# A change to a kernel

A Trainium2 kernel in Tile for eight cores. Each change is traced through the code before it is run; then its result is given, and at the end why.

## The inputs

From the reference program:

~~~python
D_MODEL = 2048
BATCH = 1
SEQ = 512
DEPTH = 2
N_META = 16
BLOCK = 128
PAD_FRONT = BLOCK - N_META
REAL_START = BLOCK
RMS_EPS = 1e-6
NEG_INF = -1e30
LOG_FLOOR = 1e-30
HA = 4
DK_A = 128
DV_A = 128
A_WIDTH = HA * DV_A
CHUNK_A = 16
HB = 16
KVH_B = 2
DH_B = 64
B_WIDTH = HB * DH_B
WINDOW = 128
ROPE_THETA = 10000.0
POOL_WINDOWS = (2, 4, 8, 16)
NG_C = 4
CG_C = 128
C_WIDTH = NG_C * CG_C
MIX_WIDTH = A_WIDTH + B_WIDTH + C_WIDTH
IN_SIZES = (HA * DK_A, HA * DK_A, A_WIDTH, A_WIDTH,
            B_WIDTH, KVH_B * DH_B, KVH_B * DH_B, B_WIDTH,
            C_WIDTH, C_WIDTH)
IN_COLS = sum(IN_SIZES)
kernel_name = "hymba_hgrn2_swa_pool_hybrid"
_drawn_inputs = setup_float32
def setup_float32(seed: int = 0) -> dict:
    key = jax.random.key(0)
    ks = jax.random.split(key, 12)
    f32 = jnp.float32
    return {
        "x": jax.random.normal(ks[0], (BATCH, SEQ, D_MODEL), f32),
        "meta_tokens": jax.random.normal(ks[1], (N_META, D_MODEL), f32),
        "lb_logits": 0.5 * jax.random.normal(ks[2], (DEPTH, HA * DK_A), f32),
        "norm_g": 1.0 + 0.02 * jax.random.normal(ks[3], (DEPTH, D_MODEL), f32),
        "w_in": jax.random.normal(ks[4], (DEPTH, D_MODEL, IN_COLS), f32) * D_MODEL ** -0.5,
        "q_norm_g": 1.0 + 0.02 * jax.random.normal(ks[5], (DEPTH, DH_B), f32),
        "k_norm_g": 1.0 + 0.02 * jax.random.normal(ks[6], (DEPTH, DH_B), f32),
        "attn_sinks": 0.5 * jax.random.normal(ks[7], (DEPTH, HB), f32),
        "hgrn_norm_g": 1.0 + 0.02 * jax.random.normal(ks[8], (DEPTH, DV_A), f32),
        "pool_w": jax.random.normal(ks[9], (DEPTH, NG_C, CG_C, CG_C), f32) * CG_C ** -0.5,
        "pool_scale": 1.0 + 0.02 * jax.random.normal(ks[10], (DEPTH, C_WIDTH), f32),
        "w_out": jax.random.normal(ks[11], (DEPTH, MIX_WIDTH, D_MODEL), f32) * MIX_WIDTH ** -0.5,
    }
def setup_float32(seed=0):
    import zlib
    import numpy as np
    out = dict(_drawn_inputs(seed))
    spreads = {}
    factors = {'lb_logits': 3.598,
     'norm_g': 3.665,
     'q_norm_g': 8.0,
     'k_norm_g': 8.0,
     'attn_sinks': 8.0,
     'hgrn_norm_g': 7.446,
     'pool_scale': 8.0}
    for name, (base, spread) in spreads.items():
        noise = np.random.default_rng([zlib.crc32(name.encode()), seed]).standard_normal(out[name].shape)
        drawn = base * np.exp(spread * noise) if base else spread * noise
        out[name] = __import__('jax').numpy.asarray(drawn.astype(out[name].dtype))
    for name, factor in factors.items():
        out[name] = (out[name] * factor).astype(out[name].dtype)
    return out
def setup_inputs():
    return {k: jnp.asarray(v).astype(jnp.bfloat16) for k, v in setup_float32(0).items()}
~~~

## The kernel

This version passes the check below. Parts that the changes do not touch are left out, as marked.

~~~python
import ml_dtypes
import numpy as np
import concourse.bass as bass
from concourse import mybir
BF = mybir.dt.bfloat16
F32 = mybir.dt.float32
ACT = mybir.ActivationFunctionType
OP = mybir.AluOpType
D = 2048
NM = 16
NT = 528
TS = [272, 256]
T0 = [0, 272]
EPS = 1e-6
FLOOR = 1e-30
NEG = -1e30
WINDOWS = (2, 4, 8, 16)
def input_shard_spec():
    return {"w_out": (None, None, ("core_a", "core_b", "hbm"))}
def _constants():
    bf = ml_dtypes.bfloat16
    c = {}
    c["ident"] = np.eye(128, dtype=np.float32).astype(bf)
    j = np.arange(128)[:, None]
    i = np.arange(128)[None, :]
# ... lines 26 to 62 left out
def kernel(tc, ins, outs):
    nc = tc.nc
    V, S, PE, G = nc.vector, nc.scalar, nc.tensor, nc.gpsimd
# ... lines 66 to 68 left out
    S.preload_act_table_set("natural_log_exp_and_others")
    pool_cm = tc.sbuf_pool(name="per", bufs=1)
    P = pool_cm.__enter__()
    inl_cache = {}
    def inl(name):
        if name not in inl_cache:
            inl_cache[name] = nc.inline_tensor(np.ascontiguousarray(cst[name]), name="c_" + name)
        return inl_cache[name]
    def ptile(shape, dt, name):
        return P.tile(shape, dt, name=name)
    rmix = [[ptile([128, 16, TS[h]], BF, f"rmix{h}") for h in range(2)]] * 2
    xT = [ptile([128, 16, TS[h]], BF, f"xT{h}") for h in range(2)]
    hT1 = xT
    win = [[ptile([128, 16, 128], BF, f"win{l}_{j}") for j in range(6)] for l in range(2)]
    def flat(t):
        return t[:].rearrange("p a b -> p (a b)")
    rss = [ptile([8, TS[h]], F32, f"rss{h}") for h in range(2)]
    gat = [flat(win[0][b]).rearrange("p (r f) -> p r f", r=8) for b in range(4)]
    shared = [t[:] for t in rmix[0]] + [t[:] for t in hT1] + [t[:] for t in rss] + gat
    xm = flat(win[1][4])[0:16]
    xb = [flat(win[1][b]) for b in range(2)]
    ident = ptile([128, 128], BF, "ident")
    nc.scalar.dma_start(out=ident[:], in_=inl("ident")[:])
    rowg = ptile([32, 128], BF, "rowg")
    nc.scalar.dma_start(out=rowg[:], in_=ins["norm_g"].rearrange("l (k p) -> (l k) p", p=128))
    nc.sync.dma_start(out=xm, in_=ins["meta_tokens"][:, :])
    for b in range(2):
        nc.sync.dma_start(out=xb[b], in_=ins["x"][0, b * 128:(b + 1) * 128, :])
    ones_f = ptile([128, 128], F32, "ones_f")
    V.memset(ones_f[:], 1.0)
    ones_b = ptile([128, 128], BF, "ones_b")
    V.memset(ones_b[:], 1.0)
    epsb = ptile([128, 1], F32, "epsb")
    V.memset(epsb[:], EPS)
    wout = [ptile([128, 16, 256], BF, f"wout{l}") for l in range(2)]
    rows = ptile([6, 128], BF, "rows")
    cosT = ptile([128, NT], F32, "cosT")
    sinT = ptile([128, NT], F32, "sinT")
    rotb = ptile([128, 128], BF, "rotb")
    bones = ptile([128, 128], BF, "bones")
    amask = ptile([128, 272], BF, "amask")
    xo = ptile([128, 4, 256], BF, "xo")
    xom = ptile([16, 256], BF, "xom")
    h0 = [ptile([128, 2, TS[h]], BF, f"h0{h}") for h in range(2)]
    h1b = [ptile([128, 2, TS[h]], BF, f"h1b{h}") for h in range(2)]
    def arm(role, cc):
        isA = role == "A"
        r = pid % 4
        nh = 1 if isA else 3
        w_r = [ins["w_in"][l].rearrange("(k p) c -> p k c", p=128) for l in range(2)]
        kv2 = (r // 2) * 64
        if isA:
            cols = [[(512 + r * 128, 128)], [(r * 128, 128)], [(1024 + r * 128, 128)],
                    [(2048 + r * 256, 64), (3072 + kv2, 64)], [(3328 + r * 256, 64), (3200 + kv2, 64)],
# ... lines 123 to 127 left out
        def load_w(l, j):
            o = 0
            for c, n in cols[j]:
                nc.sync.dma_start(out=win[l][j][:, :, o:o + n], in_=w_r[l][:, :, bass.ds(c, n)])
                o += n
        with tc.sbuf_pool(name="arm" + role, bufs=1) as A1, \
                tc.sbuf_pool(name="wk" + role, bufs=2) as W2, \
                tc.psum_pool(name="pj" + role, bufs=2) as PJ, \
                tc.psum_pool(name="pb" + role, bufs=2) as PB:
            sq_ = nc.scalar
            if isA:
                sq_.dma_start(out=rows[0:2, :], in_=ins["lb_logits"][:, bass.ds(r * 128, 128)])
                sq_.dma_start(out=rows[2:4, :], in_=ins["hgrn_norm_g"][:, :])
# ... lines 141 to 149 left out
            gsr = A1.tile([2, 128], BF, name="gsr")
            sinkb = A1.tile([128, 2, nh], BF, name="sinkb")
            h_lo = r * 4 if isA else r * 4 + 1
            sq_.dma_start(out=gsr[:], in_=ins["norm_g"][1:2, bass.ds(co, 256)].rearrange("a (c p) -> (a c) p", p=128))
            ld = nc.sync.dma_start
# ... lines 155 to 168 left out
            if isA:
                lvl = A1.tile([128, 8, 128], BF, name="lvl")
                ld(out=lvl[:], in_=inl("lvl").rearrange("p (n i) -> p n i", n=8))
            else:
                band = A1.tile([128, 400], BF, name="band")
                pw = A1.tile([128, 2, 128], BF, name="pw")
# ... lines 175 to 183 left out
            psg = PB.tile([128, 32], BF, name="psg", tag="mi")
            PE.transpose(psg[:], rowg[:], ident[0:32, 0:32])
            gam = A1.tile([128, 32], F32, name="gam")
            V.tensor_copy(gam[:], psg[:])
            prm = A1.tile([128, 6], F32, name="prm")
            def params():
                psr = PB.tile([128, 6], BF, name="psr", tag="mi")
                PE.transpose(psr[:], rows[:], ident[0:6, 0:6])
                V.tensor_copy(prm[:], psr[:])
            def gcol(l, k):
                return gam[:, l * 16 + k:l * 16 + k + 1]
            nsink = A1.tile([128, 2, nh], F32, name="nsink")
            psink = A1.tile([128, 2, nh], F32, name="psink")
            lb = A1.tile([128, 8], F32, name="lb") if isA else None
            gqs = [4] if isA else [0, 2]
            rotg = [[A1.tile([128, 128], BF, name=f"rotg{l}{t}") for t in range(len(gqs))] for l in range(2)]
            gsel = A1.tile([128, 2], F32, name="gsel")
            def setup2():
                params()
                for l in range(2):
                    for t, c in enumerate(gqs):
                        V.tensor_scalar(out=rotg[l][t][:], in0=rotb[:], scalar1=prm[:, c + l:c + l + 1], scalar2=None, op0=OP.mult)
                V.tensor_scalar(out=nsink[:], in0=sinkb[:], scalar1=-1.0, scalar2=None, op0=OP.mult)
                V.tensor_copy(psink[:], sinkb[:])
                if isA:
                    V.tensor_tensor(out=lb[:, 0:1], in0=prm[:, 0:1], in1=prm[:, 1:2], op=OP.max)
                    V.tensor_scalar(out=lb[:, 1:3], in0=prm[:, 0:2], scalar1=lb[:, 0:1], scalar2=None, op0=OP.subtract)
                    S.activation(out=lb[:, 1:3], in_=lb[:, 1:3], func=ACT.Exp)
                    V.tensor_tensor(out=lb[:, 0:1], in0=lb[:, 1:2], in1=lb[:, 2:3], op=OP.add)
                    V.reciprocal(out=lb[:, 0:1], in_=lb[:, 0:1])
                    V.tensor_tensor(out=lb[:, 3:4], in0=lb[:, 2:3], in1=lb[:, 0:1], op=OP.mult)
                    V.tensor_scalar(out=lb[:, 4:5], in0=lb[:, 3:4], scalar1=-1.0, scalar2=1.0, op0=OP.mult, op1=OP.add)
                    V.tensor_scalar(out=lb[:, 5:6], in0=lb[:, 3:4], scalar1=-1.0, scalar2=None, op0=OP.add)
                    V.tensor_scalar(out=lb[:, 6:7], in0=lb[:, 3:4], scalar1=-1.0, scalar2=FLOOR, op0=OP.mult, op1=OP.add)
                pg = PB.tile([128, 2], BF, name="pg", tag="mi")
                PE.transpose(pg[:], gsr[:], ident[0:2, 0:2])
                V.tensor_copy(gsel[:], pg[:])
            hasLo = True
            hasHi = not isA
            kz, vz = [], []
            for l in range(2):
                kz.append([None, None])
                vz.append([None, None])
                for s in range(2):
                    if (s == 1 and not hasHi):
                        continue
                    kt = A1.tile([128, NT], BF, name=f"kz{l}{s}")
                    vt = A1.tile([128, 5, 128], BF, name=f"vz{l}{s}")
                    G.memset(kt[64 * (1 - s):64 * (1 - s) + 64, :], 0.0)
                    G.memset(vt[:], 0.0)
                    kz[l][s] = kt
                    vz[l][s] = vt
            NPB = 4
            pbuf = [A1.tile([128, 384], BF, name=f"pbuf{i}") for i in range(NPB)]
# ... lines 238 to 240 left out
            rs = [[A1.tile([128, TS[h]], F32, name=f"rs{l}{h}") for h in range(2)] for l in range(2)]
            def xprep(h):
                blocks = [(xm, 16, 0), (xb[0], 128, 16), (xb[1], 128, 144)] if h == 0 else [(xb2[0], 128, 0), (xb2[1], 128, 128)]
                T = TS[h]
                for k in range(16):
                    tag = ("mi", "po", "big")[k % 3]
                    pt = PB.tile([128, T], BF, name="pxt", tag=tag)
                    for t, n, o in blocks:
                        PE.transpose(pt[:, o:o + n], t[:, k * 128:(k + 1) * 128], ident[0:n, 0:n])
                    if k % 3 != 2:
                        V.tensor_scalar(out=xT[h][:, k, :], in0=pt[:], scalar1=gcol(0, k), scalar2=None, op0=OP.mult)
                    else:
                        S.activation(out=xT[h][:, k, :], in_=pt[:], func=ACT.Copy, scale=gcol(0, k))
                    yield 0.3
            def xss(h):
                blocks = [(xm, 16, 0), (xb[0], 128, 16), (xb[1], 128, 144)] if h == 0 else [(xb2[0], 128, 0), (xb2[1], 128, 128)]
                T = TS[h]
                dgs = []
                for t, n, o in blocks:
                    ss = W2.tile([128, 1], F32, name="ss0", bufs=3)
                    if n == 16:
                        V.tensor_tensor_reduce(out=flat(win[1][4])[64:80], in0=t, in1=t, op0=OP.mult, op1=OP.add, scale=1.0,
                                               scalar=0.0, accum_out=ss[0:n, :])
                    else:
                        S.activation(out=flat(win[1][5])[0:n, :], in_=t, func=ACT.Square, accum_out=ss[0:n, :])
                    S.activation(out=ss[0:n, :], in_=ss[0:n, :], func=ACT.Ln, scale=1.0 / D, bias=epsb[0:n, :])
                    S.activation(out=ss[0:n, :], in_=ss[0:n, :], func=ACT.Exp, scale=-0.5)
                    dg = W2.tile([128, 128], F32, name="dg", bufs=3)
                    dgs.append(dg)
                    V.tensor_scalar(out=dg[0:n, 0:n], in0=ident[0:n, 0:n], scalar1=ss[0:n, :], scalar2=None, op0=OP.mult)
                yield 0
                prs = PB.tile([128, T], F32, name="prs", tag="big")
                for (t, n, o), dg in zip(blocks, dgs):
                    PE.matmul(prs[:, o:o + n], lhsT=ones_f[0:n, :], rhs=dg[0:n, 0:n], start=True, stop=True)
                V.tensor_copy(rs[0][h][:], prs[:])
                yield 0
            def hown(h):
                blocks = [(xom[:, :], 16, 0), (xo[:, 0, :], 128, 16), (xo[:, 1, :], 128, 144)] if h == 0 else \
                    [(xo[:, 2, :], 128, 0), (xo[:, 3, :], 128, 128)]
                for c in range(2):
                    pt = PB.tile([128, TS[h]], BF, name="pxo", tag="mi")
                    for t, n, o in blocks:
                        PE.transpose(pt[:, o:o + n], t[:, c * 128:(c + 1) * 128], ident[0:n, 0:n])
                    S.activation(out=h0[h][:, c, :], in_=pt[:], func=ACT.Copy)
            def rs1(h):
                prs = PB.tile([128, TS[h]], F32, name="prs1", tag="big")
                PE.matmul(prs[:], lhsT=ones_f[0:8, :], rhs=rss[h][:], start=True, stop=True)
                S.activation(out=rs[1][h][:], in_=prs[:], func=ACT.Ln, scale=1.0 / D, bias=epsb[:])
                S.activation(out=rs[1][h][:], in_=rs[1][h][:], func=ACT.Exp, scale=-0.5)
            class Fill:
                def __init__(self):
                    self.q = []
                    self.credit = 0.0
                def add(self, *gs):
                    self.q += gs
                def step(self):
                    while self.q:
                        try:
                            return next(self.q[0])
                        except StopIteration:
                            self.q.pop(0)
                    return None
                def pull(self, us):
                    self.credit = min(self.credit, 0.0) + us
                    while self.credit > 0:
                        c = self.step()
                        if c is None:
                            break
                        self.credit -= c
                def until(self, key):
                    while key not in done:
                        assert self.step() is not None, key
                def run(self, g):
                    for c in g:
                        if c:
                            self.pull(c)
                def drain(self):
                    while self.step() is not None:
                        pass
            fill = Fill()
            done = set()
            def proj(l, h, j, dst):
                src = (xT if l == 0 else hT1)[h]
                ps = PJ.tile([128, TS[h]], F32, name="pj", tag="pj")
                order = list(range(16)) if l == 0 else list(range(0, 16, 2)) + list(range(1, 16, 2))
                for i, k in enumerate(order):
                    PE.matmul(ps[:], lhsT=win[l][j][:, k, :], rhs=src[:, k, :], start=(i == 0), stop=(i == 15))
                    if i < 15:
                        yield 0.13
                V.tensor_tensor(out=dst, in0=ps[:], in1=rs[l][h][:], op=OP.mult)
                done.add((l, h, j))
                yield 0.13
            def sigm(x, T, n, name, full=None):
                if full is not None:
                    et = W2.tile([128, T], F32, name=name, bufs=1)
                    e = et[64:128, :]
                    S.activation(out=e, in_=x, func=ACT.Exp, scale=-1.0)
                    V.tensor_scalar(out=e, in0=e, scalar1=1e18, scalar2=None, op0=OP.min)
                    S.activation(out=e, in_=e, func=ACT.Ln, bias=1.0)
                    S.activation(out=e, in_=e, func=ACT.Exp, scale=-1.0)
                    return et
                e = W2.tile(x.shape, F32, name=name)
                S.activation(out=e[:], in_=x, func=ACT.Exp, scale=-1.0)
                V.tensor_scalar(out=e[:], in0=e[:], scalar1=1e18, scalar2=None, op0=OP.min)
                S.activation(out=e[:], in_=e[:], func=ACT.Ln, bias=1.0)
                S.activation(out=e[:], in_=e[:], func=ACT.Exp, scale=-1.0)
                return e
            def ropenorm(l, h, ti, qs):
                T = TS[h]
                o = T0[h]
                sq = W2.tile([128, T], BF, name="rsq")
                S.activation(out=sq[:], in_=qs, func=ACT.Square)
                pss = PB.tile([128, T], F32, name="pss", tag="big")
                yield 0.6
                PE.matmul(pss[:], lhsT=bones[:], rhs=sq[:], start=True, stop=True)
                rst = W2.tile([128, T], F32, name="rst")
                S.activation(out=rst[:], in_=pss[:], func=ACT.Ln, scale=1.0 / 64, bias=epsb[:])
                S.activation(out=rst[:], in_=rst[:], func=ACT.Exp, scale=-0.5)
                prt = PB.tile([128, T], F32, name="prt", tag="big")
                PE.matmul(prt[:], lhsT=rotg[l][ti][:], rhs=qs, start=True, stop=True)
                t1 = W2.tile([128, T], F32, name="t1")
                t2 = W2.tile([128, T], F32, name="t2")
                V.tensor_tensor(out=t2[:], in0=prt[:], in1=sinT[:, o:o + T], op=OP.mult)
                V.scalar_tensor_tensor(out=t1[:], in0=qs, scalar=prm[:, gqs[ti] + l:gqs[ti] + l + 1],
                                       in1=cosT[:, o:o + T], op0=OP.mult, op1=OP.mult)
                V.tensor_tensor(out=t1[:], in0=t1[:], in1=t2[:], op=OP.add)
                yield 1.6
                return t1, rst
            def vprep(l, h, gv):
                vo = 64 if isA else 0
                blks = [(0, 16, 0), (1, 128, 16), (2, 128, 144)] if h == 0 else [(3, 128, 0), (4, 128, 128)]
                for b, n, o in blks:
                    pt = PB.tile([128, 128], BF, name="pvt", tag="mi")
                    PE.transpose(pt[0:n, :], gv[:, o:o + n], ident[:])
                    for s in range(2):
                        if vz[l][s] is not None:
                            S.activation(out=vz[l][s][0:n, b, 64 * s:64 * s + 64], in_=pt[0:n, vo:vo + 64], func=ACT.Copy)
            def attend(l, h, heads, dsts):
# ... lines 379 to 386 left out
                for grp in groups:
# ... lines 388 to 390 left out
                    mx = W2.tile([128, n], F32, name="mx")
                    den = W2.tile([128, n], F32, name="den")
                    es = W2.tile([128, n], F32, name="es")
                    per = n // len(heads)
                    sts = []
                    for i, (b, (qh, side, hi, di)) in enumerate(grp):
                        kk = kz[l][side]
                        ps = PB.tile([128, 272], F32, name="pS", tag="big")
# ... lines 399 to 411 left out
                        st = W2.tile([128, 272], F32, name="sS", bufs=2 if isA else 4)
# ... lines 413 to 419 left out
                    def v3(t):
                        return t[0:nq, :].rearrange("p (a b) -> p a b", b=per)
# ... lines 422 to 434 left out
                    for i in sorted(range(n), key=lambda x: grp[x][0]):
# ... lines 436 to 441 left out
                        pt = PB.tile([128, 3, 128], BF, name="pPT", tag="mi")
                        pT = W2.tile([128, 3, 128], BF, name="pT")
# ... lines 444 to 466 left out
            st_f = [A1.tile([128, 128], F32, name=f"stf{i}") for i in range(2)] if isA else None
            stcnt = [0]
            def hgrn_front(l, h, zqg):
                T = TS[h]
                fill.until((l, h, 0))
                rz = sigm(zqg[:, 0, :], T, 1, "rz")
                yield 0.5
                fill.until((l, h, 1))
                rq = sigm(zqg[:, 1, :], T, 1, "rq")
                yield 1.5
                o16 = 16 if h == 0 else 0
                X = W2.tile([128, 2, T], F32, name="X", bufs=1)
                f = W2.tile([128, T], F32, name="f", bufs=1)
                if l == 0:
                    V.tensor_scalar(out=f[:], in0=rz[:], scalar1=FLOOR, scalar2=None, op0=OP.max)
                    V.tensor_scalar(out=X[:, 0, :], in0=rz[:], scalar1=-1.0, scalar2=1.0, op0=OP.mult, op1=OP.add)
                else:
                    V.tensor_scalar(out=f[:], in0=rz[:], scalar1=lb[:, 4:5], scalar2=lb[:, 6:7], op0=OP.mult, op1=OP.max)
                    V.tensor_scalar(out=f[:], in0=f[:], scalar1=lb[:, 3:4], scalar2=None, op0=OP.add)
                    V.tensor_scalar(out=X[:, 0, :], in0=rz[:], scalar1=lb[:, 5:6], scalar2=lb[:, 4:5], op0=OP.mult, op1=OP.add)
                qf = W2.tile([128, T], F32, name="qf", bufs=1)
                V.tensor_tensor(out=qf[:], in0=zqg[:, 1, :], in1=rq[:], op=OP.mult)
                kq = W2.tile([128, 2, T], BF, name="hkq")
                S.activation(out=kq[:, 0, :], in_=X[:, 0, :], func=ACT.Copy)
                S.activation(out=kq[:, 1, :], in_=qf[:], func=ACT.Copy)
                V.tensor_tensor(out=X[:, 1, :], in0=qf[:], in1=f[:], op=OP.mult)
                Wl = [W2.tile([128, T], BF, name=f"Wl{s}") for s in range(7)]
                tot = f
                xa = X[:]
                for s in range(7):
                    n = 1 << s
                    if s < 4 or h == 1:
                        off, B, toff = 0, T // (2 * n), 0
                    else:
                        off, B, toff = 16, 256 // (2 * n), (16 >> s)
                    sel = bass.AP(tensor=xa.tensor, offset=xa.offset + off,
                                  ap=[list(xa.ap[0]), [2 * n, B], [T + n, 2], [1, n]])
                    V.tensor_copy(Wl[s][:, off:off + 2 * n * B].rearrange("p (b s n) -> p b s n", b=B, s=2), sel)
                    ta = tot[:]
                    tsw = bass.AP(tensor=ta.tensor, offset=ta.offset + toff + 1,
                                  ap=[list(ta.ap[0]), [2, B], [-1, 2], [0, n]])
                    V.tensor_tensor(out=sel, in0=sel, in1=tsw, op=OP.mult)
                    ntot = W2.tile([128, T >> (s + 1)], F32, name=f"tot{s}")
                    nb = T >> (s + 1) if (s < 4 or h == 1) else B
                    noff = 0 if (s < 4 or h == 1) else (16 >> (s + 1))
                    pr = tot[:, toff:toff + 2 * nb].rearrange("p (b s) -> p b s", s=2)
                    V.tensor_tensor(out=ntot[:, noff:noff + nb], in0=pr[:, :, 0], in1=pr[:, :, 1], op=OP.mult)
                    if h == 0 and s == 3:
                        tot16 = ntot
                    tot = ntot
                    yield 0.75
                dec = W2.tile([128, 2, T], BF, name="dec")
                S.activation(out=dec[:], in_=X[:], func=ACT.Copy)
                return kq, Wl, dec, tot
            def hgrn_back(l, h, fr, zqg, vS, dst):
                T = TS[h]
                kq, Wl, dec, tot = fr
                chunks = [(0, 16), (16, 128), (144, 128)] if h == 0 else [(0, 128), (128, 128)]
                po = PB.tile([128, T], F32, name="po", tag="po", bufs=2)
                for ci, (o, n) in enumerate(chunks):
                    meta = n == 16
                    first = meta
                    nlev = 5 if meta else 8
                    pvk = PB.tile([128, 2, 128], BF, name="pvk", tag="mi")
                    PE.transpose(pvk[0:n, 0, :], vS[:, o:o + n], ident[:])
                    PE.transpose(pvk[0:n, 1, :], dec[:, 0, o:o + n], ident[:])
                    yield 0.2
                    vk = W2.tile([128, 2, 128], BF, name="vk")
                    S.activation(out=vk[0:n], in_=pvk[0:n], func=ACT.Copy)
                    am = W2.tile([128, 8, 128], BF, name="am")
                    for hf in range(2):
                        pa = PB.tile([128, 4, 128], F32, name="pa", tag="big")
                        lv = [x for x in range(4 * hf, 4 * hf + 4) if x < nlev]
                        for x in lv:
                            if x == 0:
                                PE.matmul(pa[0:n, 0, 0:n], lhsT=kq[:, 0, o:o + n], rhs=kq[:, 1, o:o + n], start=True, stop=True)
                            else:
                                w = Wl[x - 1][:, o:o + n]
                                PE.matmul(pa[0:n, x - 4 * hf, 0:n], lhsT=w, rhs=w, start=True, stop=True)
                        V.tensor_tensor(out=am[0:n, lv[0]:lv[-1] + 1, 0:n], in0=pa[0:n, 0:len(lv), 0:n],
                                        in1=lvl[0:n, lv[0]:lv[-1] + 1, 0:n], op=OP.mult)
                        yield 0.5
                    if not first:
                        stb = W2.tile([128, 128], BF, name="stb")
                        S.activation(out=stb[:], in_=st_f[stcnt[0] % 2][:], func=ACT.Copy)
                        PE.matmul(po[:, o:o + n], lhsT=stb[:], rhs=dec[:, 1, o:o + n], start=True, stop=False)
                    for x in range(nlev):
                        PE.matmul(po[:, o:o + n], lhsT=vk[0:n, 0, :], rhs=am[0:n, x, 0:n],
                                  start=(first and x == 0), stop=(x == nlev - 1))
                    if not (h == 1 and ci == 1):
                        pst = PB.tile([128, 128], F32, name="pst", tag="mi")
                        PE.matmul(pst[:], lhsT=vk[0:n, 1, :], rhs=vk[0:n, 0, :], start=True, stop=True)
                        if first:
                            V.tensor_copy(st_f[stcnt[0] % 2][:], pst[:])
                        else:
                            tot128 = tot[:, (ci - 1 if h == 0 else ci):(ci if h == 0 else ci + 1)]
                            new = st_f[(stcnt[0] + 1) % 2]
                            V.scalar_tensor_tensor(out=new[:], in0=st_f[stcnt[0] % 2][:], scalar=tot128, in1=pst[:],
                                                   op0=OP.mult, op1=OP.add)
                            stcnt[0] += 1
                fill.until((l, h, 5))
                rg = sigm(zqg[:, 2, :], T, 1, "rz")
                gate = W2.tile([128, T], F32, name="gate", bufs=1)
                V.tensor_tensor(out=gate[:], in0=zqg[:, 2, :], in1=rg[:], op=OP.mult)
                sq = W2.tile([128, T], BF, name="osq", bufs=1)
                S.activation(out=sq[:], in_=po[:], func=ACT.Square)
                yield 0.6
                pss = PB.tile([128, T], F32, name="poss", tag="big")
                PE.matmul(pss[:], lhsT=ones_b[:], rhs=sq[:], start=True, stop=True)
                rst = W2.tile([128, T], F32, name="orst", bufs=1)
                S.activation(out=rst[:], in_=pss[:], func=ACT.Ln, scale=1.0 / 128, bias=epsb[:])
                S.activation(out=rst[:], in_=rst[:], func=ACT.Exp, scale=-0.5)
                G.tensor_tensor(out=gate[:], in0=gate[:], in1=rst[:], op=OP.mult)
                V.scalar_tensor_tensor(out=dst, in0=po[:], scalar=prm[:, 2 + l:3 + l], in1=gate[:], op0=OP.mult, op1=OP.mult)
            sems = cc.sems
            mixed = {}
            def projA(l, h, d):
                T = TS[h]
                d["zqg"] = W2.tile([128, 3, T], F32, name="zqg")
                gs = [proj(l, h, t, d["zqg"][:, t, :]) for t in range(2)]
                for nm, j in (("vS", 2), ("qk", 3), ("gv", 4)):
                    d[nm] = W2.tile([128, T], BF, name=nm)
                    gs.append(proj(l, h, j, d[nm][:]))
                gs.append(proj(l, h, 5, d["zqg"][:, 2, :]))
                return gs
            def mixA(l, h, d):
                T = TS[h]
                o = T0[h]
                qk, gv, zqg, vS = d["qk"], d["gv"], d["zqg"], d["vS"]
                fr = yield from hgrn_front(l, h, zqg)
                fill.until((l, h, 3))
                t1, rst = yield from ropenorm(l, h, 0, qk[:])
                qh = W2.tile([128, T], BF, name="qh")
                V.tensor_tensor(out=qh[:], in0=t1[:], in1=rst[:], op=OP.mult)
                V.tensor_copy(kz[l][0][0:64, o:o + T], qh[64:128, :])
                fill.until((l, h, 4))
                vprep(l, h, gv)
                gr = sigm(gv[:], T, 1, "gr")
                gg = W2.tile([128, T], F32, name="gg", bufs=1)
                V.tensor_tensor(out=gg[0:64], in0=gv[0:64], in1=gr[0:64], op=OP.mult)
                pa = PB.tile([128, T], F32, name="pat", tag="po", bufs=2)
                yield from attend(l, h, [(qh, 0, 0, 0)], [(pa, {}, 0)])
                m1 = W2.tile([128, T], BF, name="m1")
                lo = 16 if (h == 0 and l == 1) else 0
                V.tensor_tensor(out=m1[0:64, lo:T], in0=pa[0:64, lo:T], in1=gg[0:64, lo:T], op=OP.mult)
                if lo:
                    V.memset(m1[0:64, 0:lo], 0.0)
                send(l, h, "m1", m1)
                m0 = W2.tile([128, T], BF, name="m0")
                yield from hgrn_back(l, h, fr, zqg, vS, m0[:])
                send(l, h, "m0", m0)
            def projB(l, h, d):
                T = TS[h]
                gs = []
                for nm, j in (("kq", 0), ("q2", 1), ("gv", 2), ("u", 3)):
                    d[nm] = W2.tile([128, T], BF, name=nm)
                    gs.append(proj(l, h, j, d[nm][:]))
                d["gs"] = W2.tile([128, 3, T], F32, name="gs")
                gs.append(proj(l, h, 4, d["gs"][:, 1, :]))
                gs.append(proj(l, h, 5, d["gs"][:, 2, :]))
                return gs
            def mixB(l, h, d):
                T = TS[h]
                o = T0[h]
                lo = 16 if (h == 0 and l == 1) else 0
                kq, q2, gv, u, gs = d["kq"], d["q2"], d["gv"], d["u"], d["gs"]
                fill.until((l, h, 0))
                t1, rst = yield from ropenorm(l, h, 0, kq[:])
                qh1 = W2.tile([128, T], BF, name="qh1")
                V.tensor_tensor(out=qh1[:], in0=t1[:], in1=rst[:], op=OP.mult)
                V.tensor_copy(kz[l][0][0:64, o:o + T], qh1[0:64, :])
                V.tensor_copy(kz[l][1][64:128, o:o + T], qh1[0:64, :])
                fill.until((l, h, 1))
                t1, rst = yield from ropenorm(l, h, 1, q2[:])
                qh2 = W2.tile([128, T], BF, name="qh2")
                V.tensor_tensor(out=qh2[:], in0=t1[:], in1=rst[:], op=OP.mult)
                fill.until((l, h, 2))
                vprep(l, h, gv)
                yield 0.4
                g0 = sigm(gv[64:128, :], T, 1, "g0", gv)
                V.tensor_tensor(out=gs[64:128, 0, :], in0=gv[64:128, :], in1=g0[64:128], op=OP.mult)
                m1 = W2.tile([128, T], BF, name="m1")
                m2 = W2.tile([128, T], BF, name="m2")
                pa1 = PB.tile([128, T], F32, name="pa1", tag="po", bufs=2)
                yield from attend_sub(l, h, [(qh1, 1, 0)], pa1, 1, 0)
                V.tensor_tensor(out=m1[64:128, lo:T], in0=pa1[64:128, lo:T], in1=gs[64:128, 0, lo:T], op=OP.mult)
                if lo:
                    V.memset(m1[64:128, 0:lo], 0.0)
                send(l, h, "m1", m1)
                fill.until((l, h, 3))
                blks = [(0, 16, 0), (1, 128, 16), (2, 128, 144)] if h == 0 else [(3, 128, 0), (4, 128, 128)]
                py = PB.tile([128, T], F32, name="py", tag="po", bufs=2)
                for b, n, ob in blks:
                    pz = PB.tile([128, 128], F32, name="pz", tag="mi")
                    PE.matmul(pz[0:n, :], lhsT=u[:, ob:ob + n], rhs=pw[:, l, :], start=True, stop=True)
                    z = zt[l][b % 2]
                    if b == 0:
                        z = zm[l]
                    V.tensor_copy(z[0:n, :], pz[0:n, :])
                    yield 0.5
                    if b == 0:
                        PE.matmul(py[:, 0:16], lhsT=z[0:16, :], rhs=band[0:16, 384:400], start=True, stop=True)
                    else:
                        zp = zm[l] if b == 1 else zt[l][(b - 1) % 2]
                        if b == 1:
                            PE.matmul(py[:, ob:ob + 128], lhsT=zp[0:16, :], rhs=band[0:16, 256:384], start=True, stop=False)
                        else:
                            PE.matmul(py[:, ob:ob + 128], lhsT=zp[:], rhs=band[:, 128:256], start=True, stop=False)
                        PE.matmul(py[:, ob:ob + 128], lhsT=z[:], rhs=band[:, 0:128], start=False, stop=True)
                fill.until((l, h, 4))
                fill.until((l, h, 5))
                rr = sigm(gs[:, 1:3, :], T, 2, "rr")
                V.tensor_tensor(out=gs[:, 1:3, :], in0=gs[:, 1:3, :], in1=rr[:], op=OP.mult)
                m0 = W2.tile([128, T], BF, name="m0")
                V.scalar_tensor_tensor(out=m0[:], in0=py[:], scalar=prm[:, 4 + l:5 + l], in1=gs[:, 1, :], op0=OP.mult, op1=OP.mult)
                send(l, h, "m0", m0)
                pa2 = PB.tile([128, T], F32, name="pa2", tag="po", bufs=2)
                yield from attend_sub(l, h, [(qh2, 0, 1), (qh2, 1, 2)], pa2, 1, 1)
                V.tensor_tensor(out=m2[:, lo:T], in0=pa2[:, lo:T], in1=gs[:, 2, lo:T], op=OP.mult)
                if lo:
                    V.memset(m2[:, 0:lo], 0.0)
                send(l, h, "m2", m2)
            def attend_sub(l, h, heads, pacc, lastside, base):
                nonlocal nsink, psink
                keep = (nsink, psink)
                k0 = heads[0][2]
                nsink = nsink[:, :, k0:k0 + len(heads)]
                psink = psink[:, :, k0:k0 + len(heads)]
                yield from attend(l, h, [(q, s, i, 0) for q, s, i in heads], [(pacc, {}, lastside)])
                nsink, psink = keep
            if not isA:
                zt = [[A1.tile([128, 128], BF, name=f"zt{l}{i}") for i in range(2)] for l in range(2)]
                zm = [A1.tile([16, 128], BF, name=f"zm{l}") for l in range(2)]
            def send(l, h, nm, m):
                buf = rmix[l][h]
                base = (l * 2 + h) * 2
                sa, sb = sems[base], sems[base + 1]
                kw = dict(repeat="R p f -> S p R f")
                if nm == "m0":
                    lo = 0 if isA else 8
                    cc.remote_dma_broadcast_einops(buf[:, lo:lo + 8, :], m[:], remote_sem=sa, **kw)
                elif nm == "m1":
                    p0, lo = (0, 4) if isA else (64, 0)
                    cc.remote_dma_broadcast_einops(buf[p0:p0 + 64, lo:lo + 8, :], m[p0:p0 + 64, :], remote_sem=sb, **kw)
                else:
                    cc.remote_dma_broadcast_einops(buf[:, 4:12, :], m[:], remote_sem=sb, **kw)
            def recv_mix(l, h):
                buf = rmix[l][h]
                base = (l * 2 + h) * 2
                cc.wait_inc(sems[base], 16, acquire=[buf[:]])
                cc.wait_inc(sems[base + 1], 24, acquire=[buf[:]])
            KORD = [(k, k) for k in range(4)] + [(12 + k, 12 + k) for k in range(4)] + \
                   [(4 + 2 * k, 4 + k) for k in range(4)] + [(5 + 2 * k, 8 + k) for k in range(4)]
            def hv(h, c):
                return hT1[h][:].rearrange("p (r c) t -> p c r t", c=2)[:, c]
            def outproj0(h):
                recv_mix(0, h)
                T = TS[h]
                buf = rmix[0][h]
                hg = W2.tile([128, 2, T], BF, name="hg", bufs=1)
                sq = W2.tile([128, 2, T], BF, name="hsq", bufs=1)
                for c in range(2):
                    ps = PJ.tile([128, T], F32, name="pO", tag="pj")
                    for i, (k, sl) in enumerate(KORD):
                        yield 0.13
                        PE.matmul(ps[:], lhsT=wout[0][:, k, c * 128:(c + 1) * 128], rhs=buf[:, sl, :], start=(i == 0), stop=(i == 15))
                    hf = W2.tile([128, T], F32, name="hf")
                    V.tensor_tensor(out=hf[:], in0=ps[:], in1=h0[h][:, c, :], op=OP.add)
                    S.activation(out=hg[:, c, :], in_=hf[:], func=ACT.Copy, scale=gsel[:, c:c + 1])
                    S.activation(out=sq[:, c, :], in_=hf[:], func=ACT.Square)
                    cc.remote_dma_broadcast_einops(hv(h, c), hg[:, c, :], remote_sem=sems[8 + 3 * h + c],
                                                   repeat="R p f -> S p R f")
                    V.tensor_copy(h1b[h][:, c, :], hf[:])
                for _ in range(8):
                    yield 0.13
                pss = PB.tile([128, T], F32, name="phs", tag="big")
                for c in range(2):
                    PE.matmul(pss[:], lhsT=ones_b[:], rhs=sq[:, c, :], start=(c == 0), stop=(c == 1))
                ssr = W2.tile([1, T], F32, name="ssr", bufs=1)
                V.tensor_copy(ssr[:], pss[0:1, :])
                s2 = sems[10 + 3 * h]
                cc.remote_dma_broadcast_einops(rss[h][:], ssr[:], remote_sem=s2, repeat="R p f -> S (R p) f")
                for c in range(2):
                    cc.wait_inc(sems[8 + 3 * h + c], 16, acquire=[hv(h, c)])
                cc.wait_inc(s2, 16, acquire=[rss[h][:]])
                yield 0
            def outproj1(h):
                recv_mix(1, h)
                buf = rmix[1][h]
                for bb in range(2):
                    b = 2 * h + bb
                    o = (16 if h == 0 else 0) + bb * 128
                    ps = PJ.tile([128, 256], F32, name="pF", tag="pj")
                    for i, (k, sl) in enumerate(KORD):
                        yield 0.13
                        PE.matmul(ps[:], lhsT=buf[:, sl, o:o + 128], rhs=wout[1][:, k, :], start=(i == 0), stop=False)
                    for c in range(2):
                        PE.matmul(ps[:, c * 128:(c + 1) * 128], lhsT=h1b[h][:, c, o:o + 128], rhs=ident[:], start=False, stop=(c == 1))
                    ob = W2.tile([128, 256], BF, name="ob")
                    S.activation(out=ob[:], in_=ps[:], func=ACT.Copy)
                    s = sems[14 + b]
                    cc.remote_dma_broadcast_einops(gat[b], ob[:], remote_sem=s, repeat="R p f -> S p R f")
                    cc.wait_inc(s, 16, acquire=[gat[b]])
                    nc.sync.dma_start(out=out[0, b * 128:(b + 1) * 128, :], in_=gat[b].rearrange("p r f -> p (r f)"))
            mix = mixA if isA else mixB
            prj = projA if isA else projB
            def exhaust(g):
                for _ in g:
                    pass
            def chain(gs):
                for g in gs:
                    yield from g
            def later(f, *a):
                f(*a)
                yield 0.0
            with tc.manual_schedule(engines={mybir.EngineType.PE}):
                d00, d01, d10, d11 = {}, {}, {}, {}
                p00, p01 = prj(0, 0, d00), prj(0, 1, d01)
                exhaust(xprep(0))
                x0 = xss(0)
                next(x0)
                exhaust(xprep(1))
                exhaust(x0)
                x1 = xss(1)
                next(x1)
                setup2()
                for j in range(6):
                    load_w(1, j)
                nc.sync.dma_start(out=wout[1][:], in_=ins["w_out"][1].rearrange("(k p) c -> p k c", p=128))
                exhaust(p00[0])
                exhaust(x1)
                for j in range(6):
                    if j:
                        fill.add(p00[j])
                    fill.add(p01[j])
                fill.run(mix(0, 0, d00))
                fill.add(later(hown, 0), later(hown, 1), outproj0(0))
                m = mix(0, 1, d01)
                fill.run(m)
                fill.drain()
                rs1(0)
                p10 = prj(1, 0, d10)
                fill.add(*p10[:3], outproj0(1), *p10[3:])
                fill.run(mix(1, 0, d10))
                fill.drain()
                rs1(1)
                p11 = prj(1, 1, d11)
                fill.add(*p11)
                fill.run(mix(1, 1, d11))
                fill.drain()
                exhaust(outproj1(0))
                exhaust(outproj1(1))
    with tc.collective(replica_groups=[list(range(8))], shared_outs=shared, sems=18) as cc:
        with tc.If(pid < 4) as cmp:
            arm("A", cc)
        with cmp.Else():
            arm("B", cc)
    pool_cm.__exit__(None, None, None)
~~~

## The check

Each version is built for the chip and then run in the instruction-level simulator with its race detector on. The run must end, and the outputs must be finite and agree with the reference within bounds. A version can fail by a data race, a semaphore race, a deadlock, NaN or inf, wrong values, a read of memory that it has not written, or a refusal by the build. The simulator fills memory that was never written with NaN and refuses most reads of bytes that still belong to an earlier tile. Tile gives a tile its slot at its first write; tiles of one tag take their slots in the order in which the code first writes them, while other ready work may be reordered; a deadlock over slots is found when the kernel is built. The race detector takes semaphore waits and drains, with what follows from them, as order. Queue order serves between TensorE's matmuls and transposes, except in the row-tile case below; on another engine it does not order a compute instruction's write after an earlier compute instruction's read, whatever the distance. It also counts as data races, when nothing orders them, two engines on one PSUM bank and 32-partition quadrant, reads included; two matmuls from different row tiles of one tiling mode into one bank and quadrant; and two Pool instructions in which different Q7 cores both read or both write the same 16 partitions, the cores being counted from each operand's start partition. A wait on an engine's compute instruction covers its earlier compute instructions. Most reads of SBUF or PSUM bytes last written under another tensor's name are refused, padding included.

## Change 1, to the kernel above

~~~diff
--- before.py
+++ after.py
@@ -98,6 +98,8 @@
     V.memset(ones_f[:], 1.0)
     ones_b = ptile([128, 128], BF, "ones_b")
     V.memset(ones_b[:], 1.0)
+    warm = ptile([128, 512], BF, "warm")
+    V.memset(warm[:], 1.0)
     epsb = ptile([128, 1], F32, "epsb")
     V.memset(epsb[:], EPS)
     wout = [ptile([128, 16, 256], BF, f"wout{l}") for l in range(2)]
@@ -244,10 +246,10 @@
                 T = TS[h]
                 for k in range(16):
                     tag = ("mi", "po", "big")[k % 3]
-                    pt = PB.tile([128, T], BF, name="pxt", tag=tag)
+                    pt = PB.tile([128, T], F32, name="pxt", tag=tag)
                     for t, n, o in blocks:
-                        PE.transpose(pt[:, o:o + n], t[:, k * 128:(k + 1) * 128], ident[0:n, 0:n])
-                    if k % 3 != 2:
+                        PE.matmul(pt[:, o:o + n], lhsT=t[:, k * 128:(k + 1) * 128], rhs=ident[0:n, 0:n], start=True, stop=True)
+                    if k % 2 == 0:
                         V.tensor_scalar(out=xT[h][:, k, :], in0=pt[:], scalar1=gcol(0, k), scalar2=None, op0=OP.mult)
                     else:
                         S.activation(out=xT[h][:, k, :], in_=pt[:], func=ACT.Copy, scale=gcol(0, k))
@@ -592,8 +594,7 @@
             def mixA(l, h, d):
                 T = TS[h]
                 o = T0[h]
-                qk, gv, zqg, vS = d["qk"], d["gv"], d["zqg"], d["vS"]
-                fr = yield from hgrn_front(l, h, zqg)
+                qk, gv, zqg, vS, fr = d["qk"], d["gv"], d["zqg"], d["vS"], d["fr"]
                 fill.until((l, h, 3))
                 t1, rst = yield from ropenorm(l, h, 0, qk[:])
                 qh = W2.tile([128, T], BF, name="qh")
@@ -615,6 +616,21 @@
                 m0 = W2.tile([128, T], BF, name="m0")
                 yield from hgrn_back(l, h, fr, zqg, vS, m0[:])
                 send(l, h, "m0", m0)
+            def frontA(l, h, d):
+                d["fr"] = yield from hgrn_front(l, h, d["zqg"])
+            def frontB(l, h, d):
+                T = TS[h]
+                o = T0[h]
+                fill.until((l, h, 0))
+                t1, rst = yield from ropenorm(l, h, 0, d["kq"][:])
+                qh1 = d["qh1"] = W2.tile([128, T], BF, name="qh1")
+                V.tensor_tensor(out=qh1[:], in0=t1[:], in1=rst[:], op=OP.mult)
+                V.tensor_copy(kz[l][0][0:64, o:o + T], qh1[0:64, :])
+                V.tensor_copy(kz[l][1][64:128, o:o + T], qh1[0:64, :])
+                fill.until((l, h, 1))
+                t1, rst = yield from ropenorm(l, h, 1, d["q2"][:])
+                qh2 = d["qh2"] = W2.tile([128, T], BF, name="qh2")
+                V.tensor_tensor(out=qh2[:], in0=t1[:], in1=rst[:], op=OP.mult)
             def projB(l, h, d):
                 T = TS[h]
                 gs = []
@@ -629,17 +645,7 @@
                 T = TS[h]
                 o = T0[h]
                 lo = 16 if (h == 0 and l == 1) else 0
-                kq, q2, gv, u, gs = d["kq"], d["q2"], d["gv"], d["u"], d["gs"]
-                fill.until((l, h, 0))
-                t1, rst = yield from ropenorm(l, h, 0, kq[:])
-                qh1 = W2.tile([128, T], BF, name="qh1")
-                V.tensor_tensor(out=qh1[:], in0=t1[:], in1=rst[:], op=OP.mult)
-                V.tensor_copy(kz[l][0][0:64, o:o + T], qh1[0:64, :])
-                V.tensor_copy(kz[l][1][64:128, o:o + T], qh1[0:64, :])
-                fill.until((l, h, 1))
-                t1, rst = yield from ropenorm(l, h, 1, q2[:])
-                qh2 = W2.tile([128, T], BF, name="qh2")
-                V.tensor_tensor(out=qh2[:], in0=t1[:], in1=rst[:], op=OP.mult)
+                gv, u, gs, qh1, qh2 = d["gv"], d["u"], d["gs"], d["qh1"], d["qh2"]
                 fill.until((l, h, 2))
                 vprep(l, h, gv)
                 yield 0.4
@@ -653,6 +659,8 @@
                 if lo:
                     V.memset(m1[64:128, 0:lo], 0.0)
                 send(l, h, "m1", m1)
+                pa2 = PB.tile([128, T], F32, name="pa2", tag="po", bufs=2)
+                yield from attend_sub(l, h, [(qh2, 0, 1), (qh2, 1, 2)], pa2, 1, 1)
                 fill.until((l, h, 3))
                 blks = [(0, 16, 0), (1, 128, 16), (2, 128, 144)] if h == 0 else [(3, 128, 0), (4, 128, 128)]
                 py = PB.tile([128, T], F32, name="py", tag="po", bufs=2)
@@ -663,7 +671,7 @@
                     if b == 0:
                         z = zm[l]
                     V.tensor_copy(z[0:n, :], pz[0:n, :])
-                    yield 0.5
+                    yield 0.4
                     if b == 0:
                         PE.matmul(py[:, 0:16], lhsT=z[0:16, :], rhs=band[0:16, 384:400], start=True, stop=True)
                     else:
@@ -673,19 +681,16 @@
                         else:
                             PE.matmul(py[:, ob:ob + 128], lhsT=zp[:], rhs=band[:, 128:256], start=True, stop=False)
                         PE.matmul(py[:, ob:ob + 128], lhsT=z[:], rhs=band[:, 0:128], start=False, stop=True)
-                fill.until((l, h, 4))
                 fill.until((l, h, 5))
                 rr = sigm(gs[:, 1:3, :], T, 2, "rr")
                 V.tensor_tensor(out=gs[:, 1:3, :], in0=gs[:, 1:3, :], in1=rr[:], op=OP.mult)
-                m0 = W2.tile([128, T], BF, name="m0")
-                V.scalar_tensor_tensor(out=m0[:], in0=py[:], scalar=prm[:, 4 + l:5 + l], in1=gs[:, 1, :], op0=OP.mult, op1=OP.mult)
-                send(l, h, "m0", m0)
-                pa2 = PB.tile([128, T], F32, name="pa2", tag="po", bufs=2)
-                yield from attend_sub(l, h, [(qh2, 0, 1), (qh2, 1, 2)], pa2, 1, 1)
                 V.tensor_tensor(out=m2[:, lo:T], in0=pa2[:, lo:T], in1=gs[:, 2, lo:T], op=OP.mult)
                 if lo:
                     V.memset(m2[:, 0:lo], 0.0)
                 send(l, h, "m2", m2)
+                m0 = W2.tile([128, T], BF, name="m0")
+                V.scalar_tensor_tensor(out=m0[:], in0=py[:], scalar=prm[:, 4 + l:5 + l], in1=gs[:, 1, :], op0=OP.mult, op1=OP.mult)
+                send(l, h, "m0", m0)
             def attend_sub(l, h, heads, pacc, lastside, base):
                 nonlocal nsink, psink
                 keep = (nsink, psink)
@@ -779,42 +784,51 @@
             def later(f, *a):
                 f(*a)
                 yield 0.0
+            front = frontA if isA else frontB
             with tc.manual_schedule(engines={mybir.EngineType.PE}):
                 d00, d01, d10, d11 = {}, {}, {}, {}
                 p00, p01 = prj(0, 0, d00), prj(0, 1, d01)
+                pw_ = PB.tile([128, 512], F32, name="pwm", tag="big")
+                for i in range(14):
+                    PE.matmul(pw_[:], lhsT=ones_b[:], rhs=warm[:], start=True, stop=True)
                 exhaust(xprep(0))
-                x0 = xss(0)
+                x0, x1 = xss(0), xss(1)
                 next(x0)
+                exhaust(p00[0])
+                exhaust(x0)
                 exhaust(xprep(1))
-                exhaust(x0)
-                x1 = xss(1)
                 next(x1)
                 setup2()
                 for j in range(6):
                     load_w(1, j)
                 nc.sync.dma_start(out=wout[1][:], in_=ins["w_out"][1].rearrange("(k p) c -> p k c", p=128))
-                exhaust(p00[0])
+                exhaust(p01[0])
                 exhaust(x1)
-                for j in range(6):
-                    if j:
-                        fill.add(p00[j])
-                    fill.add(p01[j])
+                for j in range(1, 6):
+                    fill.add(p00[j], p01[j])
+                fill.run(front(0, 0, d00))
+                fill.run(front(0, 1, d01))
                 fill.run(mix(0, 0, d00))
-                fill.add(later(hown, 0), later(hown, 1), outproj0(0))
+                fill.add(later(hown, 0), later(hown, 1))
                 m = mix(0, 1, d01)
+                for _ in range(4):
+                    fill.pull(next(m))
+                fill.add(outproj0(0))
                 fill.run(m)
                 fill.drain()
-                rs1(0)
                 p10 = prj(1, 0, d10)
-                fill.add(*p10[:3], outproj0(1), *p10[3:])
+                p11 = prj(1, 1, d11)
+                fill.add(p10[0], later(rs1, 0), p10[1], p10[2], outproj0(1), *p10[3:])
+                fill.add(p11[0], later(rs1, 1), *p11[1:])
+                fill.run(front(1, 0, d10))
                 fill.run(mix(1, 0, d10))
+                fill.run(front(1, 1, d11))
+                m = mix(1, 1, d11)
+                for _ in range(3):
+                    fill.pull(next(m))
+                fill.add(outproj1(0))
+                fill.run(m)
                 fill.drain()
-                rs1(1)
-                p11 = prj(1, 1, d11)
-                fill.add(*p11)
-                fill.run(mix(1, 1, d11))
-                fill.drain()
-                exhaust(outproj1(0))
                 exhaust(outproj1(1))
     with tc.collective(replica_groups=[list(range(8))], shared_outs=shared, sems=18) as cc:
         with tc.If(pid < 4) as cmp:
~~~

### Trace

1. The hunks, in the diff's order.
   - New SBUF tile `warm` [128,512] BF, memset to 1.0.
   - `xprep`: `pt` becomes F32 and `PE.transpose` becomes `PE.matmul` against `ident`. The V/S split becomes `k % 2`.
   - `mixA` takes `fr` from `d["fr"]`. New `frontA` and `frontB` hold the former heads of `mixA` and `mixB`.
   - `mixB`: `pa2` moves ahead of `py` (tag "po"), `m0` goes after `m2`, one `fill.until((l, h, 4))` goes, and one yield is 0.4.
   - Driver: 14 warm-up matmuls into `pwm` (tag "big"); a new order of `xprep`, `xss`, `proj` and `rs1`; both layer-0 fronts ahead of `mix(0, 0)`; `outproj0(0)` added after four yields of `m`; `outproj1(0)` added after three.

2. Does `warm` have a legal writer, reader and bank? V memsets `warm` and `ones_b` before the matmuls in code order. `pw_` is 512 fp32 = 2048 bytes, exactly one bank, which is the matmul limit the Trainium skill's PSUM page gives. Each matmul has `start=True`, and nobody reads the result. In SBUF it adds 1 KiB per partition, which is small growth. This closes.

3. `xprep`: T = 272 gives 272 × 4 = 1088 bytes, within one bank. For h = 0 the matmuls have K = 16, 128, 128 and write columns 0:16, 16:144, 144:272. Do three `start=True` matmuls in one bank spoil each other? `start` clears bits and not data, and none of the three groups accumulates, so the data stays. `t[:, cols]` as lhsT times an identity gives the transpose, and fp32 of a bf16 value times one is exact. At k = 0, 1, 15 the tags are "mi", "po", "mi" and the readers V, S, S. Both may read PSUM. This closes.

4. `mixA` and `frontA`: two fronts are now alive at once, so are there enough slots? Held from front to back are `hkq`, `Wl0..6`, `dec` and the last `tot6`, each with the pool's `bufs=2`: (0,0) takes one slot, (0,1) the other. `X`, `f`, `qf` have `bufs=1`, but their readers all lie inside `hgrn_front`, so the second front waits only on the first front's own operations. `zqg` is two-deep and `d00`, `d01` fill it. Front (1,0) comes after `mix(0, 1)` is traced, so its third use finds the first released. No cycle shows.

5. `frontB`: `qh1` and `qh2` have two slots and two live uses. `kz` columns 0:272 and 272:528 are separate for h = 0 and 1. Ropenorm's `rst`, `t1`, `t2` are consumed before the next pair is needed. No cycle shows.

6. `mixB`'s "po" order: `pa1`, `pa2`, `py` over two slots. `py` needs `pa1` free, and `pa1`'s reader, the `m1` multiply, is traced before. The next `pa1` needs `pa2` free; its reader needs `gs[:, 2]`, produced under `fill.until((l, h, 5))` earlier on PE. The dropped wait for (l,h,4) is covered, since the queue runs 4 before 5. The sends keep their semaphores: `m0` on `sa`, `m1` and `m2` on `sb`, and the totals 16 and 24 do not depend on order. This closes.

7. Driver, layer 0. `xss` has two parts. `next(x0)` runs up to its first `yield 0`, which builds the `dg` tiles only. The line `V.tensor_copy(rs[0][h][:], prs[:])` stands after that yield. The new order is `next(x0)`, `exhaust(p00[0])`, `exhaust(x0)`. What does `p00[0]` do when exhausted? It issues matmuls i = 0, ..., 7, ..., 15, with a yield after each i < 15, then `V.tensor_tensor(out=dst, in0=ps[:], in1=rs[l][h][:], op=OP.mult)` with l = 0, h = 0, then `done.add` and a last yield. `exhaust` runs the whole generator, so that multiply is traced with `rs[0][0]` as operand before the copy that writes `rs[0][0]`.

8. Does some earlier line fill `rs[0][0]`? It is created by `A1.tile([128, TS[h]], F32, name=f"rs{l}{h}")`, directly before `def xprep`, with no memset. The printed writers of `rs` are the copy in `xss` for layer 0 and the two activations in `rs1` for layer 1. `xprep(0)` writes `xT`, and the warm-up writes `pw_`. The old text had `exhaust(x0)` ahead of `exhaust(p00[0])`; the diff swaps them. Dependencies follow traced order, so the later copy becomes a write after the read and cannot serve it. The read finds a tile with no first write at all. This is followed to a failure.

9. The same in the other places. `exhaust(p01[0])` comes before `exhaust(x1)`, so `rs[0][1]` is read unwritten. `fill.add(p10[0], later(rs1, 0), ...)`: `step` stays on `q[0]` until StopIteration, so `p10[0]`'s multiply by `rs[1][0]` precedes `rs1(0)`. `p11[0]` before `later(rs1, 1)` is the fourth. All four scale tiles are read once before their only writer, in both arms. `proj` itself has no hunk, so its multiply is not deferred.

10. The remaining places. `outproj0(0)` is added after `mix(0, 0)` has traced all its sends on every core, so `recv_mix(0, 0)` can be met. `outproj1(0)` likewise follows `mix(1, 0)`. `fill.pull(next(m))` needs numeric yields; attend's are partly left out and are not judged.

11. Forecast. Slots, banks and semaphores show no fault in the lines printed. Step 8 is certain on every schedule, since it is fixed by trace order: the first projection's scaling reads `rs00`, an unwritten tile. It may be reported as a tile read with no slot, as a stall over its slot, or as NaN downstream, but the nearest class is a read of memory never written.

Verdict before the run: it reads memory that it has not written, or goes out of bounds (chance of passing: 4 in 100).

### Result

The version read memory that it had not written, or went out of bounds.

~~~text
concourse.bass_interp.WorkerFailure: Worker process crashed during simulation: 1 (exit code 1), 2 (exit code 1), 3 (exit code 1), 4 (exit code 1), 5 (exit code 1), 6 (exit code 1), 7 (exit code 1), 8 (exit code 1)
Worker 1 raised RuntimeError: Attempt to read data for sbuf tensor rs00_224 (id: 63) accessed memory that's uninitialized
(The other workers' errors are in this exception's `raised`, and on stderr.)
~~~

## Trying a fix

Step 8 found it: `rs00_224` is `rs[0][0]`, from `name=f"rs{l}{h}"` with l=0, h=0; 224 and id 63 are tool labels. Step 9 gives the other three. `proj` must finish each scale after its matmuls but before its multiply, which keeps the early projections.

~~~diff
--- before.py
+++ after.py
@@ -330,4 +330,9 @@
                     if i < 15:
                         yield 0.13
+                if j == 0:
+                    if l == 0:
+                        exhaust((x0, x1)[h])
+                    else:
+                        rs1(h)
                 V.tensor_tensor(out=dst, in0=ps[:], in1=rs[l][h][:], op=OP.mult)
                 done.add((l, h, j))
@@ -796,5 +801,4 @@
                 next(x0)
                 exhaust(p00[0])
-                exhaust(x0)
                 exhaust(xprep(1))
                 next(x1)
@@ -804,5 +808,4 @@
                 nc.sync.dma_start(out=wout[1][:], in_=ins["w_out"][1].rearrange("(k p) c -> p k c", p=128))
                 exhaust(p01[0])
-                exhaust(x1)
                 for j in range(1, 6):
                     fill.add(p00[j], p01[j])
@@ -819,6 +822,6 @@
                 p10 = prj(1, 0, d10)
                 p11 = prj(1, 1, d11)
-                fill.add(p10[0], later(rs1, 0), p10[1], p10[2], outproj0(1), *p10[3:])
-                fill.add(p11[0], later(rs1, 1), *p11[1:])
+                fill.add(*p10[:3], outproj0(1), *p10[3:])
+                fill.add(*p11)
                 fill.run(front(1, 0, d10))
                 fill.run(mix(1, 0, d10))
~~~

Each j = 0 projection now writes its scale between its sixteenth matmul and its multiply, and later projections reuse it. `next(x0)` and `next(x1)` still precede their completion, and both `rss` waits precede `rs1`. The scale takes one "big" slot whose reader follows at once. The remaining risk is a hidden fault: the numeric yields of `attend`, the SBUF total with `warm`, or the two live fronts. These look sound, so a pass is more likely than not. Chance of passing: 74 in 100.

The patched version passed the check.

The run confirms that computing each scale inside `proj` removes the uninitialized read and shows no second fault; the patched version was not run on a chip. This cures the fault: each multiply gains a real producer. It gives up the separate `later(rs1, 0)` and `later(rs1, 1)` entries. "`proj` must finish each scale after its matmuls" is too strong: only the place before the multiply is needed. The four scales were not tested singly. Calling `attend`'s yields sound guessed at left-out lines.

## Why change 1 failed

Dependencies follow code order, so a writer traced after a reader becomes a later write and supplies nothing to it. That `rs[0][0]` was read unwritten comes from the message; the order of the read and its writer comes from the code. The passing kernel protected `rs[0][0]` by `exhaust(x0)` ahead of `exhaust(p00[0])`.

A chip would be harmed too: by the code the projection would be scaled by whatever bytes SBUF held, giving wrong values (not run).

The trace in hindsight. Steps 7 and 8 decided it, by following `xss` past its first yield and finding no other writer of `rs[0][0]` in the printed lines. Step 7's claim that the part before that yield builds the `dg` tiles only is too narrow: it also writes `ss` and scratch in `win[1]`, but nothing in `rs`. Recounted: 272 × 4 = 1088 bytes and 512 × 4 = 2048 bytes hold; sixteen matmuls with fifteen yields before the multiply hold. The result settles step 11's doubt about the form: an uninitialized read in simulation, not a stall in the build. Step 9's three further inversions are not named in the message shown, and the other workers' errors are not printed; the patched version removes each. The pass also bears out steps 4 and 6 on slots, whose lines it keeps. Step 10 left `attend`'s omitted yields unjudged; steps 4 and 5 gave no full slot count, and the pass now covers both.

To carry over. When generators are reordered to overlap work, find in each the yield after which a shared tile is written and the last yield before it is read; running a consumer to exhaustion while its producer is paused before the write, or only queued behind the consumer, traces the read first.
